# Order of the start-up loads on the SP queue for layer 0, with separate completion tracking for the kept constants and the layer 0 mask tables

A Trainium2 kernel in raw Bass, reviewed for correctness before it was run.

## The reference

~~~python
import math
import jax
import jax.numpy as jnp
from jax import lax
import numpy as np
D_MODEL = 1024
BATCH = 1
SEQ = 256
DEPTH = 2
EPS = 1e-6
ROPE_THETA = 10000.0
MIX_WIDTH = 1024
RET_HEADS = 4
RET_HEAD_DIM = 128
RET_WIDTH = RET_HEADS * RET_HEAD_DIM
RET_CHUNK = 128
HGRN_HEADS = 4
HGRN_DK = 128
HGRN_DV = 128
HGRN_WIDTH = HGRN_HEADS * HGRN_DK
HGRN_CHUNK = 64
AB_IN = 4 * RET_WIDTH + 4 * HGRN_WIDTH
SB_HEADS = 4
SB_HEAD_DIM = 128
SB_WIDTH = SB_HEADS * SB_HEAD_DIM
DIFF_HEADS = 4
DIFF_QK_DIM = 64
DIFF_V_DIM = 128
DIFF_WIDTH = DIFF_HEADS * DIFF_V_DIM
CD_IN = 3 * SB_WIDTH + 3 * DIFF_WIDTH
Q_BLOCK = 128
N_GROUPS = 4
EXPERTS_PER_GROUP = 8
N_EXPERTS = N_GROUPS * EXPERTS_PER_GROUP
TOP_K = 2
EXPERT_FF = 512
ROW_BLOCK = 256
kernel_name = "hybrid_ret_hgrn2_stickbreak_diffattn_hiermoe"
F32 = jnp.float32
def rms_norm(x, gain):
    xf = x.astype(F32)
    y = xf * lax.rsqrt(jnp.mean(xf * xf, axis=-1, keepdims=True) + EPS)
    return (y * gain.astype(F32)).astype(x.dtype)
def rope_tables(positions, dim):
    inv = 1.0 / (ROPE_THETA ** (jnp.arange(0, dim, 2, dtype=F32) / dim))
    ang = positions.astype(F32)[..., None] * inv
    return jnp.cos(ang), jnp.sin(ang)
def apply_rope(x, cos, sin):
    xf = x.astype(F32)
    half = xf.shape[-1] // 2
    x1, x2 = xf[..., :half], xf[..., half:]
    return jnp.concatenate([x1 * cos - x2 * sin, x2 * cos + x1 * sin], axis=-1)
def _chunks(t, n, c):
    b, s, h, d = t.shape
    return t.astype(F32).reshape(b, n, c, h, d).transpose(1, 0, 3, 2, 4)
def retention_chunkwise(q, k, v):
    B, S, H, d = q.shape
    C = RET_CHUNK
    N = S // C
    log_gamma = jnp.log(1.0 - 2.0 ** (-5.0 - jnp.arange(H, dtype=F32)))
    qc = _chunks(q, N, C) * (d ** -0.5)
    kc = _chunks(k, N, C)
    vc = _chunks(v, N, C)
    idx = jnp.arange(C, dtype=F32)
    rel = idx[:, None] - idx[None, :]
    decay = jnp.where(rel >= 0, jnp.exp(log_gamma[:, None, None] * jnp.maximum(rel, 0.0)), 0.0)
    q_decay = jnp.exp(log_gamma[:, None] * (idx + 1.0))[:, :, None]
    k_decay = jnp.exp(log_gamma[:, None] * (C - 1.0 - idx))[:, :, None]
    chunk_decay = jnp.exp(log_gamma * C)[:, None, None]
    def step(state, inp):
        qi, ki, vi = inp
        scores = jnp.einsum('bhtd,bhsd->bhts', qi, ki) * decay
        inner = jnp.einsum('bhts,bhse->bhte', scores, vi)
        cross = jnp.einsum('bhtd,bhde->bhte', qi, state) * q_decay
        state = state * chunk_decay + jnp.einsum('bhsd,bhse->bhde', ki * k_decay, vi)
        return state, inner + cross
    state0 = jnp.zeros((B, H, d, v.shape[-1]), F32)
    _, out = lax.scan(step, state0, (qc, kc, vc))
    return out.transpose(1, 0, 3, 2, 4).reshape(B, S, H, -1)
def hgrn2_chunkwise(q, k, v, log_f):
    B, S, H, dk = q.shape
    C = HGRN_CHUNK
    N = S // C
    qc = _chunks(q, N, C) * (dk ** -0.5)
    kc = _chunks(k, N, C)
    vc = _chunks(v, N, C)
    gc = _chunks(log_f, N, C)
    causal = jnp.tril(jnp.ones((C, C), dtype=bool))[:, :, None]
    def step(state, inp):
        qi, ki, vi, gi = inp
        b = jnp.cumsum(gi, axis=2)
        diff = b[:, :, :, None, :] - b[:, :, None, :, :]
        w = jnp.exp(jnp.where(causal, diff, -jnp.inf))
        scores = jnp.einsum('bhtd,bhtsd->bhts', qi, w * ki[:, :, None, :, :])
        inner = jnp.einsum('bhts,bhse->bhte', scores, vi)
        cross = jnp.einsum('bhtd,bhde->bhte', qi * jnp.exp(b), state)
        b_last = b[:, :, -1:, :]
        state = state * jnp.swapaxes(jnp.exp(b_last), 2, 3) + jnp.einsum(
            'bhsd,bhse->bhde', ki * jnp.exp(b_last - b), vi)
        return state, inner + cross
    state0 = jnp.zeros((B, H, dk, v.shape[-1]), F32)
    _, out = lax.scan(step, state0, (qc, kc, vc, gc))
    return out.transpose(1, 0, 3, 2, 4).reshape(B, S, H, -1)
def stick_breaking_attention(q, k, v):
    S = q.shape[2]
    scale = q.shape[-1] ** -0.5
    outs = []
    for i0 in range(0, S, Q_BLOCK):
        i1 = i0 + Q_BLOCK
        z = jnp.einsum('bhqd,bhkd->bhqk', q[:, :, i0:i1], k[:, :, :i1]).astype(F32) * scale
        mask = jnp.arange(i1)[None, :] < jnp.arange(i0, i1)[:, None]
        log_beta = jax.nn.log_sigmoid(z)
        log_1mb = jnp.where(mask, jax.nn.log_sigmoid(-z), 0.0)
        after = lax.cumsum(log_1mb, axis=3, reverse=True) - log_1mb
        a = jnp.where(mask, jnp.exp(log_beta + after), 0.0)
        outs.append(jnp.einsum('bhqk,bhkd->bhqd', a, v[:, :, :i1].astype(F32)))
    return jnp.concatenate(outs, axis=2)
def differential_attention(q, k, v, lam):
    S = q.shape[3]
    scale = q.shape[-1] ** -0.5
    outs = []
    for i0 in range(0, S, Q_BLOCK):
        i1 = i0 + Q_BLOCK
        s = jnp.einsum('bhcqd,bhckd->bhcqk', q[:, :, :, i0:i1], k[:, :, :, :i1]).astype(F32) * scale
        mask = jnp.arange(i1)[None, :] <= jnp.arange(i0, i1)[:, None]
        p = jax.nn.softmax(jnp.where(mask, s, -jnp.inf), axis=-1)
        a = p[:, :, 0] - lam * p[:, :, 1]
        outs.append(jnp.einsum('bhqk,bhkd->bhqd', a, v[:, :, :i1].astype(F32)))
    return jnp.concatenate(outs, axis=2)
def retention_hgrn2_mixer(h, w_in, w_out, ret_gain, lb, hgrn_gain, cos, sin):
    B, S, _ = h.shape
    proj = h @ w_in
    rq, rk, rv, rg, hq, hf, hi, hg = jnp.split(proj, 8, axis=-1)
    rshape = (B, S, RET_HEADS, RET_HEAD_DIM)
    rq = apply_rope(rq.reshape(rshape), cos[:, :, None], sin[:, :, None])
    rk = apply_rope(rk.reshape(rshape), cos[:, :, None], sin[:, :, None])
    ret = retention_chunkwise(rq, rk, rv.reshape(rshape))
    ret = rms_norm(ret, ret_gain).reshape(B, S, RET_WIDTH) * jax.nn.silu(rg.astype(F32))
    hshape = (B, S, HGRN_HEADS, HGRN_DK)
    lb = lb.reshape(HGRN_HEADS, HGRN_DK)
    f_raw = hf.astype(F32).reshape(hshape)
    log_f = jnp.log(lb + (1.0 - lb) * jax.nn.sigmoid(f_raw))
    hk = (1.0 - lb) * jax.nn.sigmoid(-f_raw)
    hq = jax.nn.silu(hq.astype(F32)).reshape(hshape)
    hv = hi.astype(F32).reshape(B, S, HGRN_HEADS, HGRN_DV)
    o = hgrn2_chunkwise(hq, hk, hv, log_f)
    o = rms_norm(o, hgrn_gain).reshape(B, S, HGRN_HEADS * HGRN_DV) * jax.nn.silu(hg.astype(F32))
    mixed = jnp.concatenate([ret, o], axis=-1).astype(h.dtype)
    return mixed @ w_out
def stickbreak_diff_mixer(h, w_in, w_out, q_gain, k_gain, lq1, lk1, lq2, lk2, subln, cos, sin, layer_idx):
    B, S, _ = h.shape
    proj = h @ w_in
    sq, sk, sv, dq, dk, dv = jnp.split(proj, 6, axis=-1)
    sshape = (B, S, SB_HEADS, SB_HEAD_DIM)
    sq, sk, sv = [t.reshape(sshape).transpose(0, 2, 1, 3) for t in (sq, sk, sv)]
    sb = stick_breaking_attention(sq, sk, sv)
    sb = sb.transpose(0, 2, 1, 3).reshape(B, S, SB_WIDTH)
    dshape = (B, S, DIFF_HEADS, 2, DIFF_QK_DIM)
    dq = apply_rope(rms_norm(dq.reshape(dshape), q_gain), cos[:, :, None, None], sin[:, :, None, None])
    dk = apply_rope(rms_norm(dk.reshape(dshape), k_gain), cos[:, :, None, None], sin[:, :, None, None])
    dq = dq.transpose(0, 2, 3, 1, 4)
    dk = dk.transpose(0, 2, 3, 1, 4)
    dv = dv.reshape(B, S, DIFF_HEADS, DIFF_V_DIM).transpose(0, 2, 1, 3)
    lam_init = 0.8 - 0.6 * math.exp(-0.3 * layer_idx)
    lam = (jnp.exp(jnp.sum(lq1.astype(F32) * lk1.astype(F32)))
           - jnp.exp(jnp.sum(lq2.astype(F32) * lk2.astype(F32))) + lam_init)
    da = differential_attention(dq, dk, dv, lam)
    da = rms_norm(da, subln) * (1.0 - lam_init)
    da = da.transpose(0, 2, 1, 3).reshape(B, S, DIFF_WIDTH)
    mixed = jnp.concatenate([sb, da], axis=-1).astype(h.dtype)
    return mixed @ w_out
def hierarchical_moe(h, wg_r, bg_r, we_r, be_r, w_gate, w_up, w_down):
    B, S, D = h.shape
    T = B * S
    M = T * TOP_K
    hf = h.reshape(T, D)
    g_logits = (hf @ wg_r).astype(F32) + bg_r.astype(F32)
    p_group = jax.nn.softmax(g_logits, axis=-1)
    g_sel = jnp.argmax(g_logits, axis=-1)
    p_g = jnp.take_along_axis(p_group, g_sel[:, None], axis=1)
    e_logits = ((hf @ we_r).astype(F32) + be_r.astype(F32)).reshape(T, N_GROUPS, EXPERTS_PER_GROUP)
    e_in = jnp.take_along_axis(e_logits, g_sel[:, None, None], axis=1)[:, 0]
    top_v, top_i = lax.top_k(e_in, TOP_K)
    gate = p_g * jax.nn.softmax(top_v, axis=-1)
    expert = g_sel[:, None] * EXPERTS_PER_GROUP + top_i
    flat_e = expert.reshape(M)
    flat_w = gate.reshape(M)
    order = jnp.argsort(flat_e)
    sorted_e = flat_e[order]
    tok = order // TOP_K
    counts = jnp.bincount(flat_e, length=N_EXPERTS)
    padded = (counts + ROW_BLOCK - 1) // ROW_BLOCK * ROW_BLOCK
    start = jnp.cumsum(counts) - counts
    pstart = jnp.cumsum(padded) - padded
    pend = pstart + padded
    dest = pstart[sorted_e] + (jnp.arange(M) - start[sorted_e])
    n_blocks = -(-M // ROW_BLOCK) + N_EXPERTS
    P = n_blocks * ROW_BLOCK
    xs = jnp.zeros((P, D), hf.dtype).at[dest].set(hf[tok])
    block_start = jnp.arange(n_blocks) * ROW_BLOCK
    block_e = jnp.minimum(jnp.searchsorted(pend, block_start, side='right'), N_EXPERTS - 1)
    def expert_block(args):
        xb, e = args
        a = jax.nn.silu(xb @ w_gate[e]) * (xb @ w_up[e])
        return a @ w_down[e]
    y = lax.map(expert_block, (xs.reshape(n_blocks, ROW_BLOCK, D), block_e)).reshape(P, D)
    y_rows = y[dest] * flat_w[order][:, None].astype(y.dtype)
    out = jax.ops.segment_sum(y_rows, tok, num_segments=T)
    return out.reshape(B, S, D)
def setup_inputs(seed: int = 0) -> dict:
    key = jax.random.key(seed)
    ks = jax.random.split(key, 32)
    n_ab = (DEPTH + 1) // 2
    n_cd = DEPTH // 2
    def nrm(k, shape, scale):
        return jax.random.normal(k, shape, F32) * scale
    def gain(k, shape):
        return 1.0 + 0.02 * jax.random.normal(k, shape, F32)
    x = nrm(ks[0], (BATCH, SEQ, D_MODEL), 1.0)
    offset = jax.random.randint(ks[1], (BATCH, 1), 0, 1024)
    positions = (offset + jnp.arange(SEQ)[None, :]).astype(jnp.int32)
    return {
        "x": x,
        "positions": positions,
        "norm_mix": gain(ks[2], (DEPTH, D_MODEL)),
        "norm_ffn": gain(ks[3], (DEPTH, D_MODEL)),
        "w_in_ab": nrm(ks[4], (n_ab, D_MODEL, AB_IN), D_MODEL ** -0.5),
        "w_out_ab": nrm(ks[5], (n_ab, MIX_WIDTH, D_MODEL), MIX_WIDTH ** -0.5),
        "ret_gnorm": gain(ks[6], (n_ab, RET_HEADS, RET_HEAD_DIM)),
        "hgrn_lb_logits": nrm(ks[7], (DEPTH + 1, HGRN_WIDTH), 0.1),
        "hgrn_onorm": gain(ks[8], (n_ab, HGRN_HEADS, HGRN_DV)),
        "w_in_cd": nrm(ks[9], (n_cd, D_MODEL, CD_IN), D_MODEL ** -0.5),
        "w_out_cd": nrm(ks[10], (n_cd, MIX_WIDTH, D_MODEL), MIX_WIDTH ** -0.5),
        "diff_qnorm": gain(ks[11], (n_cd, DIFF_QK_DIM)),
        "diff_knorm": gain(ks[12], (n_cd, DIFF_QK_DIM)),
        "diff_lam_q1": nrm(ks[13], (n_cd, DIFF_QK_DIM), 0.1),
        "diff_lam_k1": nrm(ks[14], (n_cd, DIFF_QK_DIM), 0.1),
        "diff_lam_q2": nrm(ks[15], (n_cd, DIFF_QK_DIM), 0.1),
        "diff_lam_k2": nrm(ks[16], (n_cd, DIFF_QK_DIM), 0.1),
        "diff_subln": gain(ks[17], (n_cd, DIFF_V_DIM)),
        "router_group_w": nrm(ks[18], (DEPTH, D_MODEL, N_GROUPS), D_MODEL ** -0.5),
        "router_group_b": nrm(ks[19], (DEPTH, N_GROUPS), 0.01),
        "router_expert_w": nrm(ks[20], (DEPTH, D_MODEL, N_EXPERTS), D_MODEL ** -0.5),
        "router_expert_b": nrm(ks[21], (DEPTH, N_EXPERTS), 0.01),
        "w_gate": nrm(ks[22], (DEPTH, N_EXPERTS, D_MODEL, EXPERT_FF), D_MODEL ** -0.5),
        "w_up": nrm(ks[23], (DEPTH, N_EXPERTS, D_MODEL, EXPERT_FF), D_MODEL ** -0.5),
        "w_down": nrm(ks[24], (DEPTH, N_EXPERTS, EXPERT_FF, D_MODEL), EXPERT_FF ** -0.5),
    }
def reference(x, positions, norm_mix, norm_ffn, w_in_ab, w_out_ab, ret_gnorm, hgrn_lb_logits,
              hgrn_onorm, w_in_cd, w_out_cd, diff_qnorm, diff_knorm, diff_lam_q1, diff_lam_k1,
              diff_lam_q2, diff_lam_k2, diff_subln, router_group_w, router_group_b,
              router_expert_w, router_expert_b, w_gate, w_up, w_down):
    cos_r, sin_r = rope_tables(positions, RET_HEAD_DIM)
    cos_d, sin_d = rope_tables(positions, DIFF_QK_DIM)
    lb_table = jnp.cumsum(jax.nn.softmax(hgrn_lb_logits.astype(F32), axis=0), axis=0)
    for l in range(DEPTH):
        h = rms_norm(x, norm_mix[l])
        j = l // 2
        if l % 2 == 0:
            mix = retention_hgrn2_mixer(h, w_in_ab[j], w_out_ab[j], ret_gnorm[j], lb_table[l],
                                        hgrn_onorm[j], cos_r, sin_r)
        else:
            mix = stickbreak_diff_mixer(h, w_in_cd[j], w_out_cd[j], diff_qnorm[j], diff_knorm[j],
                                        diff_lam_q1[j], diff_lam_k1[j], diff_lam_q2[j], diff_lam_k2[j],
                                        diff_subln[j], cos_d, sin_d, l)
        x = x + mix.astype(x.dtype)
        h = rms_norm(x, norm_ffn[l])
        x = x + hierarchical_moe(h, router_group_w[l], router_group_b[l], router_expert_w[l],
                                 router_expert_b[l], w_gate[l], w_up[l], w_down[l]).astype(x.dtype)
    return x
_drawn_inputs = setup_inputs
def setup_inputs(seed=0):
    import zlib
    import numpy as np
    out = dict(_drawn_inputs(seed))
    spreads = {}
    factors = {'hgrn_lb_logits': 2.792,
     'diff_qnorm': 4.685,
     'diff_knorm': 6.85,
     'diff_lam_k1': 3.028,
     'diff_lam_k2': 2.721,
     'diff_subln': 4.081,
     'router_group_b': 3.179}
    for name, (base, spread) in spreads.items():
        noise = np.random.default_rng([zlib.crc32(name.encode()), seed]).standard_normal(out[name].shape)
        drawn = base * np.exp(spread * noise) if base else spread * noise
        out[name] = jnp.asarray(drawn.astype(out[name].dtype))
    for name, factor in factors.items():
        out[name] = (out[name] * factor).astype(out[name].dtype)
    return out
~~~

## The kernel before

This version passed the check below.

Parts that the change does not touch are left out, as marked.

~~~python
from contextlib import ExitStack
import math
import numpy as np
import concourse.bass as bass
from concourse import mybir
ALU = mybir.AluOpType
ACT = mybir.ActivationFunctionType
F32 = mybir.dt.float32
I32 = mybir.dt.int32
AX = mybir.AxisListType.X
P = 128
SEQ = 256
D = 1024
LOG_EXP = "natural_log_exp_and_others"
TC = SEQ // P
KC = D // P
HEADS = 4
HD = 128
GROUP_W = HEADS * HD
EPS = 1e-6
SUB = 16
NSUB = SEQ // SUB
LEVELS = (16, 32, 64, 128)
N_GROUPS = 4
PER_GROUP = 8
N_EXPERTS = N_GROUPS * PER_GROUP
FF = 512
FC = FF // P
TILE = 4
SLOTS = P // TILE
QUADS = N_EXPERTS // TILE
OVER_ROUNDS = SEQ // SLOTS - 1
FIRST_CONSTS = P + 96
KEPT_CONSTS = FIRST_CONSTS + 2 * P + SEQ + 32 + N_EXPERTS
N_SMALL = 19
RING = 6
WIDE = 5
UNIT = 4096
HALF = UNIT // 2
UNITS_IN = (8, 6)
UNITS_OUT = 2
PLACES_IN = ((0, 1, 2, 3, 4, 5, 0, 1), (2, 3, 4, 5, 0, 1))
PLACES_OUT = (2, 3)
PLACES_MOE = (4, 5, 0, 1, 6, 7, 8, 9, 2, 3, 10)
MATRICES = 3
PER_QUAD = MATRICES * TILE
QUARTERED = ((0, 0), (QUADS - 1, 2))
GROUPS = 6
OVER_BUFFERS = RING // 2
SCRATCH = 1024
BIG = 1e30
LAM_INIT = 0.8 - 0.6 * math.exp(-0.3 * 1)
TWO_PI_HI = 6.28125
TWO_PI_LO = 2 * math.pi - 6.28125
ROUND = 1.5 * 2.0 ** 23
F_FLOOR = math.exp(-10.0)
SCALE = HD ** -0.5
SCALE_DIFF = 64 ** -0.5
TRI = 384
BLOCKS = ((5, 4, 0, 1, 2, 6, 3, 7), (3, 4, 0, 1, 5, 2))
OUT_ORDER = ((0, 1), (1, 0))
OUT_BANK = (4, 0)
X_BANK = (0, 4)
MIX_BANKS = ((0, 2), (6, 6))
TURNED = ((5, 4), (0, 1))
TURN_BANKS = (5, 5, 6, 7)
ROOTS = ((2, 2), (20, 8), (28, 8), (2, 2), (2, 2), (44, 16), (44, 16), (44, 8), (2, 2))
# ... lines 68 to 100 left out
def build(nc, t, where, const_width, stop_after=4):
    with ExitStack() as ctx:
        def sb(name, shape, dt=F32):
            return ctx.enter_context(nc.sbuf_tensor(name, shape, dt))
        def sem(name):
            return ctx.enter_context(nc.semaphore(name))
        ring = sb("ring", [P, RING, UNIT])
        wide = sb("wide", [P, WIDE * UNIT])
        consts = sb("consts", [P, KEPT_CONSTS])
        x = sb("x", [P, TC, D])
        h = sb("h", [P, TC, KC, P])
# ... lines 112 to 115 left out
        psum = ctx.enter_context(nc.psum_tensor("psum", [P, 8, 512], F32))
        arena_w = (WIDE - 1) * UNIT
        taken = {}
        def part(who, width, shape=None, **dims):
# ... lines 120 to 123 left out
            v = wide[:, a:a + width]
            return v.rearrange(shape, **dims) if shape else v
        hT = part("last", KC * SEQ, "p (c t) -> p c t", c=KC)
        gain = part("last", D)
        def const(name):
            a, b = where[name]
            if b <= KEPT_CONSTS:
                return consts[:, a:b]
            tables, start = (masks0, KEPT_CONSTS) if b <= LAYER1_CONSTS else (masks1, LAYER1_CONSTS)
            return tables[:, a - start:b - start]
        ident, before, from_on = const("ident"), const("before"), const("from_on")
# ... lines 135 to 151 left out
        near_q = part("last", 1024, "p (h t) -> p h t", h=HEADS)
        LAYER1_CONSTS = where["strict_add"][0]
        masks0 = part("mix", LAYER1_CONSTS - KEPT_CONSTS)
        retg = part("mix", 2 * GROUP_W, "p (a n) -> p a n", a=2)
        taken["mix1"] = keep_mix
# ... lines 157 to 160 left out
        sbl = part("mix1", TRI)
        dss = part("mix1", 4 * TRI, "p (b c n) -> p b c n", b=2, c=2)
        dff = part("mix1", 2 * TRI, "p (b n) -> p b n", b=2)
        tmp1 = part("mix1", 1024)
        tmp2 = part("mix1", 1024)
        masks1 = part("mix1", const_width - LAYER1_CONSTS)
        diff_aT = part("mix1", HEADS * TRI, "p (h n) -> p h n", h=HEADS)
        sel = sb("sel", [P, TC, P])[:, :, :]
        selw = sb("selw", [P, TC, P])[:, :, :]
        spread = sb("spread", [P, TC, P])[:, :, :]
        sig = sb("sig", [P, FF])[:, :]
        y_sb = sb("y_sb", [P, D])[:, :]
        near_k = by_head(y_sb)
        rt = sb("rt", [P, 512])[:, :]
        rank = sb("rank", [P, TC, N_EXPERTS + TILE])[:, :, :]
        wtab = sb("wtab", [P, TC, N_EXPERTS + TILE])[:, :, :]
        picked = sb("picked", [P, TC, N_EXPERTS])[:, :, :]
        xT = mixed[:, 0, :].rearrange("p (c s) -> p c s", c=KC)
        act_h = mixed[:, 1, 0:FF].rearrange("p (c s) -> p c s", c=FC)
        actT = mixed[:, 1, FF:2 * FF].rearrange("p (c s) -> p c s", c=FC)
        rw = sb("rw", [P, 2, KC, 36])
        rb = sb("rb", [P, 2, 36])
        gcol = sb("gcol", [P, 2, KC])
        lbt = sb("lbt", [P, 3, HEADS])
        lbw = sb("lbw", [P, 4, HEADS])
        dg = sb("dg", [P, 2, 64])
        dlam = sb("dlam", [P, 4, 64])
        subln = sb("subln", [P, HD])
        over_i = sb("over_i", [P, 2], I32)
        names = ["small_landed", "x_landed", "first_landed", "pos_landed", "lb_landed", "masks_landed", "consts_landed", "gain_landed", "gain_used", "unit_used", "stored",
                 "act_turn", "dve_turn", "rope_args", "rope_ready", "pos_ready",
                 "squares", "normed", "h_turned", "hT_ready", "lb_in", "lb_exp",
                 "f_sig", "f_ready", "f_log", "cum_ready", "q_sig", "mid_in", "mid_exp", "level_in", "level_exp", "near_ready",
                 "levels_ready", "scores_done", "st_ready", "pv_done", "sq_out", "out_used",
                 "roped", "turned", "turned_sb", "val_ready", "gate_sig", "gated", "mix_turned", "mixT_ready",
                 "out_first", "added", "finished", "finished_first",
                 "stick_abs", "stick_log", "stick_l", "stick_r", "stick_arg", "stick_a",
                 "diff_in", "diff_max", "diff_exp", "diff_a", "diff_turned", "diff_aT", "lam_dot", "lam_exp",
                 "logits_done", "group_max", "group_exp", "top_diff", "top_exp", "picked_ready", "ranks_done",
                 "route_ready", "norm_sq", "root_in", "root_out", "router_ready", "x_turned", "xT_first", "xT_second"]
        S = {n: sem(n) for n in names}
        proj_used = [sem(f"proj_used{i}") for i in range(2)]
        unit_landed = [sem(f"unit_landed{i}") for i in range(RING + WIDE)]
        over_landed = {(l, i): sem(f"over{l}_landed{i}") for l in range(2) for i in range(OVER_BUFFERS)}
        MOE_NAMES = ["sel_ready", "gathered", "xT_ready", "sig_ready", "act_ready",
                     "turned", "actT_ready", "y_ready", "spread_done", "round_done", "added",
                     "turn", "used"]
        M = {l: {n: sem(f"moe{l}_{n}") for n in MOE_NAMES} for l in range(2)}
        block = ctx.enter_context(nc.Block())
        n_moe = QUADS * PER_QUAD
        in_turn = []
        for l in range(2):
            in_turn += [(l, n, p) for n, p in enumerate(PLACES_IN[l] + PLACES_OUT)]
            in_turn += [(l, UNITS_IN[l] + UNITS_OUT + u, PLACES_MOE[u % len(PLACES_MOE)]) for u in range(n_moe)]
        def unit_base(layer):
            return layer * (UNITS_IN[0] + UNITS_OUT + n_moe)
        def moe_base(layer):
            return unit_base(layer) + UNITS_IN[layer] + UNITS_OUT
        def unit_place(layer, n):
            l, m, place = in_turn[unit_base(layer) + n]
            assert (l, m) == (layer, n)
            return place
        def expert_unit(layer, u):
            return UNITS_IN[layer] + UNITS_OUT + u
        def unit_free(layer, n):
            place = unit_place(layer, n)
# ... lines 227 to 232 left out
        def slot(layer, n):
            place = unit_place(layer, n)
            return ring[:, place, :] if place < RING else wide[:, (place - RING) * UNIT:(place - RING + 1) * UNIT]
        def group_buffer(b):
            return ring[:, 2 * b:2 * b + 2, :].rearrange("p u (h n) -> p (u h) n", n=HALF)
# ... lines 238 to 244 left out
        def wait_projected(eng, n):
            eng.wait_ge(S["unit_used"], n if n <= UNITS_IN[0] else unit_base(1) + n - UNITS_IN[0])
        def flat(a):
            return a.rearrange("p a b -> p (a b)")
# ... lines 249 to 251 left out
        def _(sp):
            w_in = (t["w_in_ab"], t["w_in_cd"])
            w_out = (t["w_out_ab"], t["w_out_cd"])
            def load_unit(layer, n, dst_cols, src):
                if unit_free(layer, n):
                    sp.wait_ge(S["unit_used"], unit_free(layer, n))
                sp.dma_start(dst_cols(slot(layer, n)), src).then_inc(unit_landed[unit_place(layer, n)], 16)
            def load_expert_unit(layer, u):
                quad, matrix, j = u // PER_QUAD, u // TILE % MATRICES, u % TILE
                w, rows = (("w_gate", KC), ("w_up", KC), ("w_down", FC))[matrix]
                if (quad, matrix) in QUARTERED:
                    part_ = slice(j * (rows // 4), (j + 1) * (rows // 4))
                    src = t[w][layer, quad * TILE:(quad + 1) * TILE].rearrange("e (p c) n -> p e c n", c=rows)[:, :, part_, :]
                    load_unit(layer, expert_unit(layer, u), lambda s: s.rearrange("p (e n) -> p e n", e=TILE),
                              src.rearrange("p e c n -> p e (c n)"))
                else:
                    src = t[w][layer, quad * TILE + j].rearrange("(p c) n -> p (c n)", c=rows)
                    load_unit(layer, expert_unit(layer, u), lambda s: s, src)
            def group_source(layer, quad, j):
                w, rows = (("w_gate", KC), ("w_up", KC), ("w_down", FC))[j // 2]
                part_ = slice((j % 2) * (rows // 2), (j % 2 + 1) * (rows // 2))
                src = t[w][layer, bass.ds(quad * TILE, TILE)].rearrange("e (p c) n -> p e c n", c=rows)[:, :, part_, :]
                return src.rearrange("p e c n -> p e (c n)")
            sp.dma_start(x[:, :, :], t["x"].rearrange("b (c p) d -> p (b c) d", p=P)).then_inc(S["x_landed"], 16)
            sp.dma_start(consts[:, 0:FIRST_CONSTS], t["consts"][:, 0:FIRST_CONSTS]).then_inc(S["first_landed"], 16)
            sp.dma_start(gain[:, :], t["norm_mix"][0:1, :].broadcast_to([P, D])).then_inc(S["gain_landed"], 16)
            def load_in(layer, n):
                b = BLOCKS[layer][n]
                src = w_in[layer][0].rearrange("(p c) n -> p c n", c=KC)[:, :, b * 512:(b + 1) * 512]
                load_unit(layer, n, lambda s: s.rearrange("p (c n) -> p c n", c=KC), src)
            load_in(0, 0)
            with nc.allow_non_contiguous_dma("small tables"):
                sp.dma_start(pos_i[:, :], t["positions"].rearrange("b (c p) -> p (b c)", p=P)).then_inc(S["pos_landed"], 16)
                sp.dma_start(lbt[:, :, :], t["hgrn_lb_logits"].rearrange("r (h p) -> p r h", p=P)).then_inc(S["lb_landed"], 16)
                load_in(0, 1)
                sp.dma_start(consts[:, FIRST_CONSTS:], t["consts"][:, FIRST_CONSTS:KEPT_CONSTS]).then_inc(S["consts_landed"], 16)
                sp.dma_start(masks0, t["consts"][:, KEPT_CONSTS:LAYER1_CONSTS]).then_inc(S["consts_landed"], 16)
                small_loads = [
                    (retg[:, 0, :], t["ret_gnorm"].rearrange("a h d -> a (h d)").broadcast_to([P, GROUP_W])),
                    (retg[:, 1, :], t["hgrn_onorm"].rearrange("a h d -> a (h d)").broadcast_to([P, GROUP_W])),
                    (dg[:, 0, :], t["diff_qnorm"].broadcast_to([P, 64])),
                    (dg[:, 1, :], t["diff_knorm"].broadcast_to([P, 64])),
                    (dlam[:, 0, :], t["diff_lam_q1"].broadcast_to([P, 64])),
                    (dlam[:, 1, :], t["diff_lam_k1"].broadcast_to([P, 64])),
                    (dlam[:, 2, :], t["diff_lam_q2"].broadcast_to([P, 64])),
                    (dlam[:, 3, :], t["diff_lam_k2"].broadcast_to([P, 64])),
                    (subln[:, :], t["diff_subln"].broadcast_to([P, HD])),
                ]
                for l in range(2):
                    small_loads.append((gcol[:, l, :], t["norm_ffn"][l].rearrange("(c p) -> p c", p=P)))
                    small_loads.append((rw[:, l, :, 0:4], t["router_group_w"][l].rearrange("(c p) n -> p c n", p=P)))
                    small_loads.append((rw[:, l, :, 4:36], t["router_expert_w"][l].rearrange("(c p) n -> p c n", p=P)))
                    small_loads.append((rb[:, l, 0:4], t["router_group_b"][l:l + 1, :].broadcast_to([P, 4])))
                    small_loads.append((rb[:, l, 4:36], t["router_expert_b"][l:l + 1, :].broadcast_to([P, 32])))
                for dst, src in small_loads:
                    sp.dma_start(dst, src).then_inc(S["small_landed"], 16)
            assert len(small_loads) == N_SMALL
            for layer in range(2):
                base = unit_base(layer)
                for n in range(2 if layer == 0 else 0, UNITS_IN[layer]):
                    load_in(layer, n)
                if layer == 1:
                    sp.wait_ge(S["finished_first"], 1)
                    sp.dma_start(masks1, t["consts"][:, LAYER1_CONSTS:]).then_inc(S["masks_landed"], 16)
                sp.wait_ge(S["gain_used"], 2 * layer + 1)
                sp.dma_start(gain[:, :], t["norm_ffn"][layer:layer + 1, :].broadcast_to([P, D])).then_inc(S["gain_landed"], 16)
                for n in range(UNITS_OUT):
                    rows = slice(512 * OUT_ORDER[layer][n], 512 * (OUT_ORDER[layer][n] + 1))
                    src = w_out[layer][0, rows, :].rearrange("(c p) n -> p c n", p=P)
                    load_unit(layer, UNITS_IN[layer] + n, lambda s: s.rearrange("p (c n) -> p c n", c=4), src)
                mb = moe_base(layer)
                for u in range(4):
                    load_expert_unit(layer, u)
                sp.wait_ge(S["gated"], 2 * (layer + 1))
                for u in range(4, 10):
                    load_expert_unit(layer, u)
                sp.wait_ge(S["logits_done"], layer + 1)
                sp.wait_ge(S["normed"], TC * (2 * layer + 2))
                for u in range(10, n_moe):
                    load_expert_unit(layer, u)
                sp.wait_ge(S["route_ready"], layer + 1)
                count = sp.value_load(over_i[0:1, layer:layer + 1], min_val=0, max_val=SEQ)
                with sp.If(count > SLOTS):
                    sp.wait_ge(S["unit_used"], mb + n_moe)
                    m = M[layer]
                    def over_group(n, quad, j):
                        if not (isinstance(n, int) and n == 0 and j < OVER_BUFFERS):
                            sp.wait_ge(m["used"], n * GROUPS + (j + 1 - OVER_BUFFERS))
                        sp.dma_start(group_buffer(j % OVER_BUFFERS), group_source(layer, quad, j)).then_inc(
# ... lines 341 to 353 left out
                if layer == 0:
                    sp.wait_ge(S["gain_used"], 2)
                    sp.wait_ge(S["unit_used"], last_use(0, RING + WIDE - 1))
                    sp.dma_start(gain[:, :], t["norm_mix"][1:2, :].broadcast_to([P, D])).then_inc(S["gain_landed"], 16)
            sp.wait_ge(S["finished"], 1)
            sp.dma_start(t["out"].rearrange("b (c p) d -> p (b c) d", p=P), x[:, :, :]).then_inc(S["stored"], 16)
            sp.wait_ge(S["stored"], 16)
        ACC, GATE, UP, YB = 0, 4, 5, 6
        def wait_matrices(eng, layer, rnd, i, matrices):
            if isinstance(rnd, int):
                eng.wait_ge(S["unit_used"], i * PER_QUAD + (moe_base(layer) + matrices * TILE))
            else:
                eng.wait_ge(M[layer]["used"], (rnd - 1) * (QUADS * GROUPS) + i * GROUPS + 2 * matrices)
        def start_sums(pe, layer, rnd):
# ... lines 368 to 371 left out
        def moe_pe(pe, layer, over, rnd):
# ... lines 373 to 402 left out
            def matrix(i, matrix, out, inp, rows, width):
# ... lines 404 to 408 left out
                for c in range(rows):
                    if quartered and c % per == 0:
                        wait_unit(pe, layer, units[c // per])
                    for n in range(width // 512):
                        for e in range(TILE):
                            if not quartered and c == 0 and n == 0:
                                wait_unit(pe, layer, units[e])
                            slots = slice(e * SLOTS, (e + 1) * SLOTS)
                            unit, at = (units[c // per], (e * per + c % per) * width) if quartered else (units[e], c * width)
                            mm = pe.matmul(psum[slots, out + n, :], inp[:, c, slots],
                                           slot(layer, unit)[:, at + 512 * n:at + 512 * (n + 1)],
                                           start=c == 0, stop=c == rows - 1)
                            if not quartered and c == rows - 1 and n == width // 512 - 1:
                                mm.then_inc(S["unit_used"], 1)
                    if quartered and (c + 1) % per == 0:
                        mm.then_inc(S["unit_used"], 1)
            if over:
                start_sums(pe, layer, rnd)
# ... lines 427 to 431 left out
            def quad(i, last=False):
# ... lines 433 to 437 left out
                pe.wait_ge(m["sel_ready"], n17 + i + 2)
                gather(1 if last else KC)
                pe.wait_ge(m["act_ready"], n16 + i + 1)
                for c in range(FC):
# ... lines 442 to 448 left out
            if over:
                with pe.Fori(0, QUADS) as i:
                    quad(i)
            else:
                for i in range(QUADS):
                    quad(i, last=i == QUADS - 1)
# ... lines 455 to 476 left out
        def moe_dve(dve, layer, over, rnd, after_one_hots=None):
            m = M[layer]
            n17, n16 = rnd * (QUADS + 1), rnd * QUADS
            STEPS = 1
# ... lines 481 to 547 left out
        def norm_apply(dve, n):
            dve.wait_ge(S["gain_landed"], 16 * (n + 1))
            for tc in range(TC):
                nc.vector.scalar_tensor_tensor(
# ... lines 552 to 554 left out
            dve.wait_ge(S["normed"], TC * (n + 1))
            nc.vector.memset(small[:, 4:5], 0.0).then_inc(S["gain_used"], 1)
        def turn_h(pe, n):
            for tc in range(TC):
# ... lines 559 to 579 left out
        def mixT(half):
            return hT[:, 4:8, :] if half else y_sb.rearrange("p (c t) -> p c t", c=4)
        def keep_mixT(layer, half, copy):
            b = MIX_BANKS[layer][half]
# ... lines 584 to 588 left out
        def _(pe):
            def project(layer, n, meanwhile=None):
                g = (0, UNITS_IN[0])[layer] + n
                wait_unit(pe, layer, n)
                if g >= 2:
# ... lines 594 to 596 left out
                turned = BLOCKS[layer][n] in TURNED[layer]
                for m in range(HEADS if turned else TC):
                    for c in range(KC):
                        if turned:
                            mm = pe.matmul(banks[:, m // 2, (m % 2) * SEQ:(m % 2 + 1) * SEQ],
                                           w[:, c, m * P:(m + 1) * P], hT[:, c, :], start=c == 0, stop=c == KC - 1)
                        else:
                            mm = pe.matmul(banks[:, m, :], hT[:, c, m * P:(m + 1) * P], w[:, c, :],
                                           start=c == 0, stop=c == KC - 1)
                        for step in (meanwhile or {}).get(m * KC + c + 1, ()):
                            step()
                mm.then_inc(S["unit_used"], 1)
            def causal(bank, q, k):
                pe.matmul(psum[:, bank, 0:SEQ], k[:, 0:P], q, start=True, stop=True)
# ... lines 611 to 623 left out
            def turn_half(layer, half):
# ... lines 625 to 627 left out
                elif half == 0:
                    pe.wait_ge(S["diff_aT"], HEADS)
                else:
                    pe.wait_ge(S["mixT_ready"], 2 * layer + 1)
                turn_mixed(pe, layer, half)
            def project_out(layer, meanwhile):
                for half in range(2):
                    pe.wait_ge(S["mixT_ready"], 2 * layer + half + 1)
                    wait_unit(pe, layer, UNITS_IN[layer] + half)
                    w = slot(layer, UNITS_IN[layer] + half).rearrange("p (c n) -> p c n", c=4)
                    for tc in range(TC):
                        for c in range(4):
# ... lines 640 to 645 left out
                        if half == 1 and tc == 0:
                            mm.then_inc(S["out_first"], 1)
                    mm.then_inc(S["unit_used"], 1)
            def route_and_experts(layer):
                turn_x(pe, layer)
# ... lines 651 to 670 left out
                with pe.Else():
                    pe.nop()
            pe.wait_ge(S["first_landed"], 16)
            turn_h(pe, 0)
            pe.wait_ge(S["hT_ready"], 2)
# ... lines 676 to 682 left out
            def scores_hgrn(hd):
                pe.wait_ge(S["near_ready"], 1)
                bank = next_scores()
                def at(t):
                    return t if t < P else t + SEQ - P
                for lo in range(0, SEQ, P):
                    pe.matmul(psum[:, bank, at(lo):at(lo) + P], near_k[:, hd, lo:lo + P], near_q[:, hd, lo:lo + P],
                              start=True, stop=True, skip_group_check=True)
                pe.wait_ge(S["levels_ready"], len(LEVELS))
                for width, x_level in reversed(list(zip(LEVELS, levels))):
                    for lo in range(0, SEQ, 2 * width):
                        mid = lo + width
                        cols = at(mid) if width < P else P
                        mm = pe.matmul(psum[lo % P:lo % P + width, bank, cols:cols + width], x_level[:, hd, lo:mid],
                                       x_level[:, hd, mid:mid + width], start=True, stop=True, skip_group_check=True)
# ... lines 698 to 734 left out
            def stick_scores(hd):
                if hd >= 1:
                    pe.wait_ge(S["stick_abs"], hd)
                else:
                    pe.wait_ge(S["turned_sb"], 6)
                causal(4, qT[:, hd, :], kT[:, hd, :]).then_inc(S["scores_done"], 1)
            def stick_sums(hd):
                pe.wait_ge(S["stick_l"], hd + 1)
                if hd >= 1:
                    pe.wait_ge(S["stick_arg"], hd)
                else:
                    pe.wait_ge(S["diff_aT"], 2)
                pe.matmul(psum[:, 5, 0:SEQ], from_on, sbl[:, 0:SEQ], start=True, stop=False, skip_group_check=True)
# ... lines 748 to 750 left out
            def diff_scores(hd):
                if hd >= 1:
                    pe.wait_ge(S["diff_in"], hd)
                else:
                    pe.wait_ge(S["turned_sb"], 5)
                for part_ in range(2):
# ... lines 757 to 804 left out
        def _(act):
# ... lines 806 to 839 left out
            nc.scalar.preload_act_table_set(LOG_EXP)
            act.wait_ge(S["x_landed"], 16)
            norm_act(act, 0)
            take_root(act, turn)
# ... lines 844 to 959 left out
        def _(pool):
            for layer in range(2):
                pool.wait_ge(S["gain_landed"], 16 * (2 * layer + 2))
                for tc in range(TC):
                    pool.wait_ge(S["added"], 2 * layer + tc + 1)
# ... lines 965 to 967 left out
                pool.wait_ge(S["normed"], TC * (2 * layer + 2))
                nc.gpsimd.memset(small[:, 62 + layer:63 + layer], 0.0).then_inc(S["gain_used"], 1)
        @block.vector
        def _(dve):
            turn = InTurn(dve, S["dve_turn"])
            V = nc.vector
# ... lines 974 to 976 left out
            def finish_mixer(layer):
                dve.wait_ge(S["mix_turned"], 2 * layer + 2)
                keep_mixT(layer, 1, V.tensor_copy).then_inc(S["mixT_ready"], 1)
                for tc in range(TC):
                    if tc == 0:
                        dve.wait_ge(S["out_first"], layer + 1)
                    else:
                        dve.wait_ge(S["unit_used"], moe_base(layer))
                    V.tensor_tensor(x[:, tc, :], x[:, tc, :], flat(psum[:, OUT_BANK[layer] + 2 * tc:OUT_BANK[layer] + 2 * tc + 2, :]),
                                    ALU.add).then_inc(S["added"], 1)
# ... lines 987 to 1090 left out
            def take_over_rounds(layer):
# ... lines 1092 to 1097 left out
                with dve.Else():
                    dve.nop()
            dve.wait_ge(S["x_landed"], 16)
            norm_root(dve, turn, 0)
            norm_apply(dve, 0)
            dve.wait_ge(S["first_landed"], 16)
            dve.wait_ge(S["pos_landed"], 16)
            hT_half(0)
            turn(V.tensor_copy(small[:, 5:7], pos_i[:, :]))
            for tc in range(TC):
                turn(V.tensor_scalar(sin_t[:, tc, :], const("inv_freq"), small[:, 5 + tc:6 + tc], None, ALU.mult))
            turn(V.tensor_scalar(cos_t, sin_t, 1 / (2 * math.pi), ROUND, ALU.mult, ALU.add))
            turn(V.tensor_scalar(cos_t, cos_t, -ROUND, None, ALU.add))
            turn(V.scalar_tensor_tensor(sin_t, cos_t, -TWO_PI_HI, sin_t, ALU.mult, ALU.add))
            turn(V.scalar_tensor_tensor(sin_t, cos_t, -TWO_PI_LO, sin_t, ALU.mult, ALU.add))
            and_wait(dve, V.tensor_scalar(sin_t, sin_t, 3.14159, -3.14159, ALU.min, ALU.max), S["rope_args"], 1)
            dve.wait_ge(S["lb_landed"], 16)
            lb4 = small[:, 44:48]
            turn(V.tensor_tensor(lb4, lbt[:, 0, :], lbt[:, 1, :], ALU.max))
            turn(V.tensor_tensor(lb4, lb4, lbt[:, 2, :], ALU.max))
            and_wait(dve, V.tensor_tensor(lbt[:, :, :], lbt[:, :, :], lb4.unsqueeze(1).broadcast_to([P, 3, HEADS]), ALU.subtract),
                     S["lb_in"], 1)
            dve.wait_ge(S["lb_exp"], 1)
            turn(V.tensor_tensor(lb4, lbt[:, 0, :], lbt[:, 1, :], ALU.add))
            turn(V.tensor_tensor(lb4, lb4, lbt[:, 2, :], ALU.add))
            turn(V.reciprocal(lb4, lb4))
            turn(V.tensor_tensor(lbw[:, 0, :], lbt[:, 0, :], lb4, ALU.mult))
            turn(V.tensor_scalar(lbw[:, 1, :], lbw[:, 0, :], -1.0, 1.0, ALU.mult, ALU.add))
            dve.wait_ge(S["rope_ready"], 1)
            turn(V.tensor_tensor(cos_t, cos_t, cos_t, ALU.mult))
            turn(V.tensor_scalar(cos_t, cos_t, -2.0, 1.0, ALU.mult, ALU.add))
            dve.wait_ge(S["f_sig"], 1)
            for hd in range(HEADS):
                cols = slice(hd * SEQ, (hd + 1) * SEQ)
                V.tensor_scalar(tmp[:, cols], tmp[:, cols], lbw[:, 1, hd:hd + 1], lbw[:, 0, hd:hd + 1], ALU.mult, ALU.add)
                r = V.tensor_scalar(k2T[:, hd, :], cumf[:, hd, :], lbw[:, 1, hd:hd + 1], None, ALU.mult)
            turn(r)
            and_wait(dve, V.tensor_scalar(tmp, tmp, F_FLOOR, None, ALU.max), S["f_ready"], 1)
            dve.wait_ge(S["f_log"], 1)
            dve.wait_ge(S["consts_landed"], 32)
            for hd in range(HEADS):
                r = V.tensor_tensor_scan(cumf[:, hd, :], ones, tmp[:, hd * SEQ:(hd + 1) * SEQ], 0.0, ALU.mult, ALU.add)
            and_wait(dve, r, S["cum_ready"], 1)
            sub = flat(cumf).rearrange("p (i s) -> p i s", s=SUB)
            V.tensor_tensor(tmp.rearrange("p (i s) -> p i s", s=SUB), sub,
                            sub[:, :, SUB // 2 - 1].unsqueeze(2).broadcast_to([P, HEADS * NSUB, SUB]),
                            ALU.subtract).then_inc(S["mid_in"], 1)
            def sides(a, width):
                v = flat(a).rearrange("p (i b s) -> p i b s", b=2, s=width)
                return v[:, :, 0, :], v[:, :, 1, :]
            for width, x_level in zip(LEVELS, levels):
                keys, queries = sides(cumf, width)
                key_part, query_part = sides(x_level, width)
                border = keys[:, :, width - 1].unsqueeze(2).broadcast_to([P, HEADS * SEQ // (2 * width), width])
                V.tensor_tensor(key_part, border, keys, ALU.subtract)
                V.tensor_tensor(query_part, queries, border, ALU.subtract).then_inc(S["level_in"], 1)
            dve.wait_ge(S["q_sig"], 1)
            and_wait(dve, V.tensor_tensor(flat(q2T), flat(proj(1)), flat(q2T), ALU.mult), proj_used[1], 1)
            dve.wait_ge(S["mid_exp"], 1)
            V.tensor_tensor(flat(near_k), flat(near_k), flat(k2T), ALU.mult)
            V.tensor_tensor(flat(near_q), flat(near_q), flat(q2T), ALU.mult).then_inc(S["near_ready"], 1)
            for i, (width, x_level) in enumerate(zip(LEVELS, levels)):
                dve.wait_ge(S["level_exp"], i + 1)
                for dst, src in zip(sides(x_level, width), (sides(k2T, width)[0], sides(q2T, width)[1])):
                    r = V.tensor_tensor(dst, dst, src, ALU.mult)
                r.then_inc(S["levels_ready"], 1)
            def rope_ret(g, col):
                wait_projected(dve, g + 1)
                t12 = tmp.rearrange("p (a c h d) -> p a c h d", a=2, c=TC, h=HEADS)
                and_wait(dve, rope_by_head(heads(proj(g)), heads(mixed[:, :, col:col + GROUP_W]), HD, slice(0, 64),
                                           t12[:, 0], t12[:, 1]), S["roped"], g - 1)
                V.memset(small[:, 4:5], 0.0).then_inc(proj_used[g % 2], 1)
            def mask(k, dst, table):
                dve.wait_ge(S["scores_done"], k + 1)
                V.tensor_tensor(dst, psum[:, 4 + k % 2, 0:TRI], table, ALU.mult).then_inc(S["st_ready"], 1)
            def silu_gate(g, dst):
                dve.wait_ge(S["gate_sig"], g - 5)
                and_wait(dve, V.tensor_tensor(dst, flat(proj(g)), dst, ALU.mult), proj_used[g % 2], 4)
            def gated_norm(which, bank, col):
                dve.wait_ge(S["sq_out"], which + 1)
                r = inverse_rms(tmp.rearrange("p (n d) -> p n d", d=HD), 20 + 8 * which, 8, HD)
                out = mixed[:, :, col:col + GROUP_W]
                o = heads(psum[:, bank:bank + 2, :])
                and_wait(dve, V.tensor_tensor(heads(out), o, r.rearrange("p (c h) -> p c h", c=TC).unsqueeze(3)
                                              .broadcast_to([P, TC, HEADS, HD]), ALU.mult), S["out_used"], which + 1)
                g = retg[:, which, :].unsqueeze(1).broadcast_to([P, TC, GROUP_W])
                turn(V.tensor_tensor(out, out, g, ALU.mult))
            def gate_it(which, gate, col):
                out = mixed[:, :, col:col + GROUP_W]
                V.tensor_tensor(out, out, gate.rearrange("p h t -> p (h t)").rearrange("p (c n) -> p c n", c=TC),
                                ALU.mult).then_inc(S["gated"], 1)
            decay = lambda hd: const("decay")[:, hd * TRI:(hd + 1) * TRI]
            rope_ret(2, 0)
            mask(0, st2[:, 0, :], const("causal_scale"))
            rope_ret(3, GROUP_W)
            mask(1, st2[:, 1, :], const("causal_scale"))
            mask(2, st2[:, 2, :], const("causal_scale"))
            for hd in range(HEADS):
                if hd >= 2:
                    dve.wait_ge(S["pv_done"], hd - 1)
                mask(3 + hd, st[:, hd % 2, :], decay(hd))
            mask(7, st2[:, 3, :], const("causal_scale"))
            dve.wait_ge(S["small_landed"], 16 * N_SMALL)
            for l in range(2):
                V.tensor_tensor(rw[:, l], rw[:, l], gcol[:, l, :].unsqueeze(2).broadcast_to([P, KC, 36]),
                                ALU.mult).then_inc(S["router_ready"], 1)
            gated_norm(0, 6, 0)
            silu_gate(6, flat(kT))
            gate_it(0, kT, 0)
            gated_norm(1, 4, GROUP_W)
            silu_gate(7, flat(qT))
            gate_it(1, qT, GROUP_W)
            finish_mixer(0)
            route(0)
            moe_dve(dve, 0, 0, 0, gates)
            take_over_rounds(0)
            turn(V.memset(small[:, 4:5], 0.0))
            V.memset(small[:, 4:5], 0.0).then_inc(S["finished_first"], 1)
            norm_root(dve, turn, 2)
            norm_apply(dve, 2)
            hT_half(2)
            for i in range(2):
                turn(V.tensor_tensor(dlam[:, 2 * i, :], dlam[:, 2 * i, :], dlam[:, 2 * i + 1, :], ALU.mult))
# ... lines 1221 to 1289 left out
            qk_norm_rope(1)
            dve.wait_ge(S["masks_landed"], 16)
            diff_in(0)
            diff_in(1)
# ... lines 1294 to 1320 left out
PARAMS = ["x", "positions", "norm_mix", "norm_ffn", "w_in_ab", "w_out_ab", "ret_gnorm", "hgrn_lb_logits",
# ... lines 1322 to 1324 left out
def kernel(**inputs):
    import concourse.bacc as bacc
    from concourse.bass_utils import run_bass_kernel_spmd
    nc = bacc.Bacc("TRN2", target_bir_lowering=False, num_devices=1, dynamic_dma_scratch_size=SCRATCH)
    consts, where = shape_constants()
    arrays = {f"in_{n}": np.ascontiguousarray(inputs[n]) for n in PARAMS}
    arrays["in_consts"] = consts
    t = {n[3:]: nc.dram_tensor(n, a.shape, mybir.dt.from_np(a.dtype), kind="ExternalInput").ap()
         for n, a in arrays.items()}
    t["out"] = nc.dram_tensor("out", (1, SEQ, D), F32, kind="ExternalOutput").ap()
    build(nc, t, where, consts.shape[1])
    r = run_bass_kernel_spmd(nc, [arrays], core_ids=[0])
    return r.results[0]["out"]
~~~

## The change

The first mixer should receive its projection weights sooner. Input units 2 and 3 of layer 0 are therefore issued ahead of the layer 0 mask tables and the small tables, which are needed later. The mask tables get their own semaphore, `masks0_landed`, so that the HGRN scan waits only for the kept constants. The vector engine waits for the masks just before the first masked scores.

~~~diff
--- before.py
+++ after.py
@@ -186,9 +186,9 @@
         dg = sb("dg", [P, 2, 64])
         dlam = sb("dlam", [P, 4, 64])
         subln = sb("subln", [P, HD])
         over_i = sb("over_i", [P, 2], I32)
-        names = ["small_landed", "x_landed", "first_landed", "pos_landed", "lb_landed", "masks_landed", "consts_landed", "gain_landed", "gain_used", "unit_used", "stored",
+        names = ["small_landed", "x_landed", "first_landed", "pos_landed", "lb_landed", "masks0_landed", "masks_landed", "consts_landed", "gain_landed", "gain_used", "unit_used", "stored",
                  "act_turn", "dve_turn", "rope_args", "rope_ready", "pos_ready",
                  "squares", "normed", "h_turned", "hT_ready", "lb_in", "lb_exp",
                  "f_sig", "f_ready", "f_log", "cum_ready", "q_sig", "mid_in", "mid_exp", "level_in", "level_exp", "near_ready",
                  "levels_ready", "scores_done", "st_ready", "pv_done", "sq_out", "out_used",
@@ -284,9 +284,11 @@
                 sp.dma_start(pos_i[:, :], t["positions"].rearrange("b (c p) -> p (b c)", p=P)).then_inc(S["pos_landed"], 16)
                 sp.dma_start(lbt[:, :, :], t["hgrn_lb_logits"].rearrange("r (h p) -> p r h", p=P)).then_inc(S["lb_landed"], 16)
                 load_in(0, 1)
                 sp.dma_start(consts[:, FIRST_CONSTS:], t["consts"][:, FIRST_CONSTS:KEPT_CONSTS]).then_inc(S["consts_landed"], 16)
-                sp.dma_start(masks0, t["consts"][:, KEPT_CONSTS:LAYER1_CONSTS]).then_inc(S["consts_landed"], 16)
+                load_in(0, 2)
+                load_in(0, 3)
+                sp.dma_start(masks0, t["consts"][:, KEPT_CONSTS:LAYER1_CONSTS]).then_inc(S["masks0_landed"], 16)
                 small_loads = [
                     (retg[:, 0, :], t["ret_gnorm"].rearrange("a h d -> a (h d)").broadcast_to([P, GROUP_W])),
                     (retg[:, 1, :], t["hgrn_onorm"].rearrange("a h d -> a (h d)").broadcast_to([P, GROUP_W])),
                     (dg[:, 0, :], t["diff_qnorm"].broadcast_to([P, 64])),
@@ -307,9 +309,9 @@
                     sp.dma_start(dst, src).then_inc(S["small_landed"], 16)
             assert len(small_loads) == N_SMALL
             for layer in range(2):
                 base = unit_base(layer)
-                for n in range(2 if layer == 0 else 0, UNITS_IN[layer]):
+                for n in range(4 if layer == 0 else 0, UNITS_IN[layer]):
                     load_in(layer, n)
                 if layer == 1:
                     sp.wait_ge(S["finished_first"], 1)
                     sp.dma_start(masks1, t["consts"][:, LAYER1_CONSTS:]).then_inc(S["masks_landed"], 16)
@@ -1133,9 +1135,9 @@
                 r = V.tensor_scalar(k2T[:, hd, :], cumf[:, hd, :], lbw[:, 1, hd:hd + 1], None, ALU.mult)
             turn(r)
             and_wait(dve, V.tensor_scalar(tmp, tmp, F_FLOOR, None, ALU.max), S["f_ready"], 1)
             dve.wait_ge(S["f_log"], 1)
-            dve.wait_ge(S["consts_landed"], 32)
+            dve.wait_ge(S["consts_landed"], 16)
             for hd in range(HEADS):
                 r = V.tensor_tensor_scan(cumf[:, hd, :], ones, tmp[:, hd * SEQ:(hd + 1) * SEQ], 0.0, ALU.mult, ALU.add)
             and_wait(dve, r, S["cum_ready"], 1)
             sub = flat(cumf).rearrange("p (i s) -> p i s", s=SUB)
@@ -1187,8 +1189,9 @@
                 V.tensor_tensor(out, out, gate.rearrange("p h t -> p (h t)").rearrange("p (c n) -> p c n", c=TC),
                                 ALU.mult).then_inc(S["gated"], 1)
             decay = lambda hd: const("decay")[:, hd * TRI:(hd + 1) * TRI]
             rope_ret(2, 0)
+            dve.wait_ge(S["masks0_landed"], 16)
             mask(0, st2[:, 0, :], const("causal_scale"))
             rope_ret(3, GROUP_W)
             mask(1, st2[:, 1, :], const("causal_scale"))
             mask(2, st2[:, 2, :], const("causal_scale"))
~~~

## The check

The check is the build for the chip, then a run in the instruction-level simulator with its race detector on. The run must end, and the outputs must be finite and agree with the reference within bounds. The ways it can end:

A. it passes
B. a data race: two accesses to the same memory (SBUF, PSUM or DRAM) that nothing orders, a PSUM bank conflict among them
C. a semaphore race: a wait that different increments can meet, or an increment or clear that is not ordered with a wait and can change what the wait sees
D. deadlock or hang: instructions wait on each other for ever, whether the build finds the cycle, the simulator stops, or the run times out
E. NaN or inf turns up in an output or on the way
F. wrong values: finite, but they differ from the reference by more than the check allows
G. a read of memory that was never written or still holds another tile's data, or an access out of bounds
H. the build refuses the kernel: no space, an operand or instruction that the hardware rules do not allow, or a check of the builder such as low-precision accumulation
I. the chip stops the program with an error

## The review, before the run

**Semaphore counts.** Before the change, `consts_landed` received 16 from the kept constants and 16 from `masks0`, and the scan waited for 32. Now one DMA raises it to 16 and the wait is `dve.wait_ge(S["consts_landed"], 16)`. The Trainium skill's DMA page warns that a partial count on a semaphore shared by two transfers in flight does not say which bytes landed. That hazard would exist had `masks0` stayed on `consts_landed`, but it moved: `masks0_landed` has one DMA and one wait of 16. `masks_landed` remains the separate layer 1 semaphore, with one DMA and a wait of 16 before `diff_in(0)`. A wait for 32 on `consts_landed` in a part left out would now hang. The only one shown is the edited one.

**Reads between the old wait and the new one.** The scan reads `ones`. `KEPT_CONSTS` adds `2 * P + SEQ + 32 + N_EXPERTS` to the first block. This fits `before`, `from_on`, a SEQ-wide `ones` and two index tables, so `ones` should lie in `consts`. The first block was already covered by `first_landed`. Between scan and masks, the vector engine runs the level differences, the products with the exponentials and `rope_ret(2, 0)`. These read `cumf`, `k2T`, `q2T`, the rope tables and PSUM, not `masks0`. The first visible reads of the mask tables are `const("causal_scale")` in `mask(0, ...)` and later `decay(hd)`. All come after `dve.wait_ge(S["masks0_landed"], 16)` on the same engine.

**Other engines.** PE reads `ident` behind `first_landed`. It reads `from_on` behind `stick_l` in layer 1, long after the vector engine waited for the kept constants. No visible ACT or Pool instruction reads `masks0`.

**Reuse of the `masks0` bytes.** They are in the `mix` arena, which wide units 6 to 9 overwrite. SP issues those after `sp.wait_ge(S["gated"], 2 * (layer + 1))`. Both `gated` increments of layer 0 follow the new wait and all mask reads in the vector program. Thus the mask DMA's write and its readers precede the overwrite. `masks1` waits for `finished_first`, which is later still. `retg` is a separate `part("mix", ...)` allocation and keeps its own `small_landed` wait.

**Moved weight loads.** Units 2 and 3 use places 2 and 3 of `PLACES_IN[0] = (0, 1, 2, 3, 4, 5, 0, 1)`. Neither place has an earlier user, so `unit_free` should return zero and SP does not stall before `masks0`. The remaining loop is `range(4 if layer == 0 else 0, UNITS_IN[layer])`. Units 0 and 1, then 2 and 3, then 4 to 7 are each issued once. Their order within the unit sequence is unchanged, and so are the `unit_landed` increments per place. Unit 6 is still the first to reuse a place, behind `unit_used`.

**Deadlock.** SP issues `masks0` before its first blocking wait, so the new vector wait does not depend on vector progress. The nine base entries plus five for each of two layers still make 19 small loads, matching `16 * N_SMALL`.

**Build.** The edit adds one semaphore. The visible lists give 80 named, 2 `proj_used`, 11 `unit_landed`, 6 `over_landed` and 26 MoE semaphores, or 125. This is below the 256 on the core, of which some are reserved. No tile, shape or address changes.

**Numerics.** No arithmetic changes. Only load order and wait placement move.

**Least trusted place.** The single late wait must cover every reader of `masks0`, and every other wait on `consts_landed` must allow for its new total of 16. The omitted ACT and PE parts could break either condition, but the visible data flow gives neither engine a reason to read those tables in layer 0.

Chances: A 0.91, B 0.03, C 0.01, D 0.02, E 0.005, F 0.01, G 0.01, H 0.004, I 0.001.

Forecast: A

## The result

The version passed the check. It also gave the right result on a Trainium2 chip.

## An earlier try

An earlier version of this change failed with a semaphore race:

~~~text
SemaphoreRace: DVE (I-4777) waits for semaphore $106 consts_landed >= 16, which can be met by SP (I-59) (incremented it to 16) and also by SP (I-62) (incremented it to 32): on hardware the wait may pass after either.
~~~

From that version to this one:

~~~diff
--- before.py
+++ after.py
@@ -181,19 +181,19 @@
         rw = sb("rw", [P, 2, KC, 36])
         rb = sb("rb", [P, 2, 36])
         gcol = sb("gcol", [P, 2, KC])
         lbt = sb("lbt", [P, 3, HEADS])
         lbw = sb("lbw", [P, 4, HEADS])
         dg = sb("dg", [P, 2, 64])
         dlam = sb("dlam", [P, 4, 64])
         subln = sb("subln", [P, HD])
         over_i = sb("over_i", [P, 2], I32)
-        names = ["small_landed", "x_landed", "first_landed", "pos_landed", "lb_landed", "masks_landed", "consts_landed", "gain_landed", "gain_used", "unit_used", "stored",
+        names = ["small_landed", "x_landed", "first_landed", "pos_landed", "lb_landed", "masks0_landed", "masks_landed", "consts_landed", "gain_landed", "gain_used", "unit_used", "stored",
                  "act_turn", "dve_turn", "rope_args", "rope_ready", "pos_ready",
                  "squares", "normed", "h_turned", "hT_ready", "lb_in", "lb_exp",
                  "f_sig", "f_ready", "f_log", "cum_ready", "q_sig", "mid_in", "mid_exp", "level_in", "level_exp", "near_ready",
                  "levels_ready", "scores_done", "st_ready", "pv_done", "sq_out", "out_used",
                  "roped", "turned", "turned_sb", "val_ready", "gate_sig", "gated", "mix_turned", "mixT_ready",
                  "out_first", "added", "finished", "finished_first",
                  "stick_abs", "stick_log", "stick_l", "stick_r", "stick_arg", "stick_a",
                  "diff_in", "diff_max", "diff_exp", "diff_a", "diff_turned", "diff_aT", "lam_dot", "lam_exp",
                  "logits_done", "group_max", "group_exp", "top_diff", "top_exp", "picked_ready", "ranks_done",
@@ -281,19 +281,19 @@
                 load_unit(layer, n, lambda s: s.rearrange("p (c n) -> p c n", c=KC), src)
             load_in(0, 0)
             with nc.allow_non_contiguous_dma("small tables"):
                 sp.dma_start(pos_i[:, :], t["positions"].rearrange("b (c p) -> p (b c)", p=P)).then_inc(S["pos_landed"], 16)
                 sp.dma_start(lbt[:, :, :], t["hgrn_lb_logits"].rearrange("r (h p) -> p r h", p=P)).then_inc(S["lb_landed"], 16)
                 load_in(0, 1)
                 sp.dma_start(consts[:, FIRST_CONSTS:], t["consts"][:, FIRST_CONSTS:KEPT_CONSTS]).then_inc(S["consts_landed"], 16)
                 load_in(0, 2)
                 load_in(0, 3)
-                sp.dma_start(masks0, t["consts"][:, KEPT_CONSTS:LAYER1_CONSTS]).then_inc(S["consts_landed"], 16)
+                sp.dma_start(masks0, t["consts"][:, KEPT_CONSTS:LAYER1_CONSTS]).then_inc(S["masks0_landed"], 16)
                 small_loads = [
                     (retg[:, 0, :], t["ret_gnorm"].rearrange("a h d -> a (h d)").broadcast_to([P, GROUP_W])),
                     (retg[:, 1, :], t["hgrn_onorm"].rearrange("a h d -> a (h d)").broadcast_to([P, GROUP_W])),
                     (dg[:, 0, :], t["diff_qnorm"].broadcast_to([P, 64])),
                     (dg[:, 1, :], t["diff_knorm"].broadcast_to([P, 64])),
                     (dlam[:, 0, :], t["diff_lam_q1"].broadcast_to([P, 64])),
                     (dlam[:, 1, :], t["diff_lam_k1"].broadcast_to([P, 64])),
                     (dlam[:, 2, :], t["diff_lam_q2"].broadcast_to([P, 64])),
                     (dlam[:, 3, :], t["diff_lam_k2"].broadcast_to([P, 64])),
@@ -1184,19 +1184,19 @@
                                               .broadcast_to([P, TC, HEADS, HD]), ALU.mult), S["out_used"], which + 1)
                 g = retg[:, which, :].unsqueeze(1).broadcast_to([P, TC, GROUP_W])
                 turn(V.tensor_tensor(out, out, g, ALU.mult))
             def gate_it(which, gate, col):
                 out = mixed[:, :, col:col + GROUP_W]
                 V.tensor_tensor(out, out, gate.rearrange("p h t -> p (h t)").rearrange("p (c n) -> p c n", c=TC),
                                 ALU.mult).then_inc(S["gated"], 1)
             decay = lambda hd: const("decay")[:, hd * TRI:(hd + 1) * TRI]
             rope_ret(2, 0)
-            dve.wait_ge(S["consts_landed"], 32)
+            dve.wait_ge(S["masks0_landed"], 16)
             mask(0, st2[:, 0, :], const("causal_scale"))
             rope_ret(3, GROUP_W)
             mask(1, st2[:, 1, :], const("causal_scale"))
             mask(2, st2[:, 2, :], const("causal_scale"))
             for hd in range(HEADS):
                 if hd >= 2:
                     dve.wait_ge(S["pv_done"], hd - 1)
                 mask(3 + hd, st[:, hd % 2, :], decay(hd))
             mask(7, st2[:, 3, :], const("causal_scale"))
~~~

## Which parts matter

Each of these was run through the same check:

- the change without its part at lines 288 to 288 (from `sp.dma_start(masks0, t["consts"][:, KEPT_CONSTS:LAYER1_CONSTS]).then_i`) of the kernel before: failed with a semaphore race ("SemaphoreRace: DVE (I-4775) waits for semaphore $107 consts_landed >= 16, which can be met by SP (I-59) (incremented it to 16) and also by SP (I-60) (incremented it to 32): on hardware the wait may pass after either.")
- the change without its part at lines 1137 to 1137 (from `dve.wait_ge(S["consts_landed"], 32)`) of the kernel before: deadlocked ("DeadlockException: Deadlock detected! / simulate(): machine quiescent with 67 timeline(s) still parked — deadlock: /   core 0 I-4318: parked on SemWait { wait: SyncWait { sync_type: semaphore, id: 128, ant_name: Some("mid_in"), wait_mode: sem_ge_imm, wait_value: Some(1), wait_reg: None }, receive_overhead_ns: 8 }")
- the change without its part at lines 1191 to 1191 (from `mask(0, st2[:, 0, :], const("causal_scale"))`) of the kernel before: failed with a data race ("RaceCondition: Single-core race (core 0) / READ(wide) without proper synchronization with prior op WRITE(wide) that updates masks0_landed to 16, but this READ only waited on masks0_landed >= 0. The prior op is SDMA packets on HWDGE queue of SP (qSPDynamicHW) engines 0,1,2,3,4,5,6,7,8,9,10,11,12,13,14,15 (#10 on engine 0). / Prior Instruction I-62 :  SP DMACopy out=[dt.float32@wide_set+12544:[[20480, 128], [1, 1920]]] in=[dt.float32@in_consts_set+800:[[3488, 128], [1, 1920]]] queue=qSPDynamicHW mode=Copy oob_is_err=True cce_op=AluOpType.bypass single_pack")

## Why

The change holds because the kept constants and the layer 0 masks now land on different semaphores, and the vector engine waits on each before its visible reads of that transfer. `consts_landed` and `masks0_landed` each receive one DMA worth 16, and each has one visible wait for 16.

**One DMA per counted wait.** The scan waits with `dve.wait_ge(S["consts_landed"], 16)`, which only the DMA into `consts[:, FIRST_CONSTS:]` can meet. The earlier try kept `masks0` on `consts_landed` and failed with a semaphore race. The wait for 16 could be met by "SP (I-59) (incremented it to 16) and also by SP (I-62) (incremented it to 32)". Leaving out the edit at line 288 gave the same fault, with I-60 in place of I-62. Program order on SP did not make the count of 16 belong to the first transfer.

The step from 62 to 60 fits that run lacking the two inserted loads. That run also left units 2 and 3 unloaded, since the later loop started at 4, but the semaphore race was reported first.

**The lowered total.** With `masks0` moved away, `consts_landed` ends at 16. In the run that kept `dve.wait_ge(S["consts_landed"], 32)`, the vector engine could never pass that line. In code order the wait comes first, then the scans, then the subtraction with `.then_inc(S["mid_in"], 1)`. The deadlock report shows an instruction parked on `mid_in` for value 1. The only visible increment of `mid_in` therefore stood behind the impossible wait. The report does not name the parked engine, and that wait is in lines left out.

**The new wait before the masks.** Moving the semaphore takes away the cover that the old wait for 32 gave the mask tables. The line `dve.wait_ge(S["masks0_landed"], 16)` restores it before `mask(0, st2[:, 0, :], const("causal_scale"))`. Without that line the run reported a data race: a read of `wide` that "only waited on masks0_landed >= 0" against I-62.

One wait is enough for all eight masked tiles, because `mask(0, ...)` to `mask(7, ...)` follow it on the same engine. The copy in that report is 1920 columns wide. This equals five tables of `TRI` = 384: four for `decay` and one for `causal_scale`.

**Reuse of the mask bytes.** The report puts `masks0` at column 12544 of `wide`, so it spans 12544 to 14463. Place 9 covers columns 12288 to 16383, and in `PLACES_MOE` it first belongs to layer 0 expert unit 7. SP issues that unit in `range(4, 10)`, behind `sp.wait_ge(S["gated"], 2 * (layer + 1))`. Both layer 0 increments of `gated` come after the last `mask` call in the vector program.

**The moved loads.** Units 2 and 3 go to places 2 and 3, which no earlier unit uses. The later loop starts at 4, so each input unit is issued once. Had its start stayed at 2, units 2 and 3 would have been issued twice; no such run is shown.

**What is not settled.** The runs do not show whether the new order saves time, nor whether moving unit 2 or unit 3 alone matters. That no ACT, PE or Pool instruction in the omitted lines reads `masks0` early rests on the passing race check, not on printed code.

## On a chip

This version also gave the right result on a Trainium2 chip, so correctness was seen there, though timing was not shown. The Trainium skill's page "DMA: Bandwidth & Descriptors" says that completion is not in order per issuing engine, so one good chip run does not show every order in which the loads can land. The safety of the other orders rests on the code, where each of the two transfers has a semaphore of its own and the vector engine waits for the full 16 before its visible reads of that transfer.

## The review in hindsight

The forecast was right. The deciding step was the semaphore count: "That hazard would exist had `masks0` stayed on `consts_landed`, but it moved". The earlier try and the run without the line 288 edit both failed in that way.

The review also saw that a remaining wait for 32 "would now hang", which the run with the old wait confirmed. It placed the first visible mask reads behind the new wait, and the data race without that line shows that the wait is needed.

There is one real looseness. The overwrite of `masks0` was argued for wide places 6 to 9 as a group, because the offset was in lines left out. The argument holds for any of those places. The race report later fixed the bytes inside place 9, behind the same `gated` wait.

## What to carry to other kernels

When two DMAs in flight raise one semaphore, a wait for the first one's share can be met by either, even if one engine issued both in order. When both can be in flight together, give a transfer its own semaphore before letting a reader wait for less than the total.

Splitting a semaphore takes at least three edits together: the increment, the lowered total in every old wait, and a new wait, or other proven order, before the first read of the moved transfer on each engine that the old total covered. Here, leaving out any one gave a different fault: a semaphore race, a deadlock and a data race.
